# A change to a kernel

A Trainium2 kernel in raw Bass. Each change is traced through the code before it is run; then its result is given, and at the end why.

## The inputs

From the reference program:

~~~python
D_MODEL = 1024
BATCH = 1
SEQ = 512
DEPTH = 2
N_EVEN = (DEPTH + 1) // 2
N_ODD = DEPTH // 2
HG_HEADS = 4
HG_DK = 128
HG_DV = 128
HG_WIDTH = HG_HEADS * HG_DK
HG_CHUNK = 32
CV_CH = D_MODEL - HG_HEADS * HG_DV
CV_K = 31
IN_COLS = 4 * HG_WIDTH + 2 * CV_CH
POOL_WINDOWS = (2, 4, 8, 16)
POOL_GROUPS = len(POOL_WINDOWS)
POOL_CH = D_MODEL // POOL_GROUPS
MEM_LEN = 256
XA_HEADS = 4
XA_DH = D_MODEL // XA_HEADS
D_FF = -(-(8 * D_MODEL) // (3 * 256)) * 256
ALPHA = (2 * DEPTH) ** 0.25
BETA = (8 * DEPTH) ** -0.25
LN_EPS = 1e-5
RMS_EPS = 1e-6
N_A_LAYERS = DEPTH // 2
N_B_LAYERS = DEPTH - N_A_LAYERS
GLA_HEADS = 4
GLA_KEY_DIM = D_MODEL // 2
GLA_VAL_DIM = D_MODEL
GLA_HK = GLA_KEY_DIM // GLA_HEADS
GLA_HV = GLA_VAL_DIM // GLA_HEADS
GLA_GATE_RANK = 16
GLA_GATE_NORM = 16.0
GLA_CHUNK = 64
A_PROJ = 2 * GLA_KEY_DIM + 2 * GLA_VAL_DIM + GLA_GATE_RANK
SWA_HEAD_DIM = 64
SWA_Q_HEADS = D_MODEL // SWA_HEAD_DIM
SWA_GROUP = 8
SWA_KV_HEADS = SWA_Q_HEADS // SWA_GROUP
def setup_inputs(seed=0):
    out = dict(first_inputs(seed))
    for name, value in second_inputs(seed + 1).items():
        if name != "x":
            out[name + "_2"] = value
    return out
def setup_inputs(seed=0):
    import zlib
    import numpy as np
    out = dict(_drawn_inputs(seed))
    spreads = {}
    factors = {'lb_param': 4.502,
     'mem_ln_g': 8.0,
     'mem_ln_b': 3.469,
     'hg_norm_g': 8.0,
     'cv_b': 5.804,
     'cv_ln_g': 8.0,
     'cv_ln_b': 8.0,
     'pool_scale': 6.3,
     'a_onorm_2': 4.872,
     'kv_norm_2': 8.0,
     'b_sinks_2': 35.172,
     'ln_mlp_2': 3.784,
     'ln_final_2': 7.449}
    for name, (base, spread) in spreads.items():
        noise = np.random.default_rng([zlib.crc32(name.encode()), seed]).standard_normal(out[name].shape)
        drawn = base * np.exp(spread * noise) if base else spread * noise
        out[name] = __import__('jax').numpy.asarray(drawn.astype(out[name].dtype))
    for name, factor in factors.items():
        out[name] = (out[name] * factor).astype(out[name].dtype)
    return out
~~~

## The kernel

This version passes the check below. Parts that the changes do not touch are left out, as marked.

~~~python
import math
from contextlib import ExitStack
import numpy as np
import concourse.bass as bass
from concourse import mybir
F32 = mybir.dt.float32
F32R = mybir.dt.float32r
U32 = mybir.dt.uint32
ACT = mybir.ActivationFunctionType
ALU = mybir.AluOpType
AX = mybir.AxisListType
D, T, P = 1024, 512, 128
KT = D // P
TT = T // P
MEM = 256
MT = MEM // P
UNIT = 2048
# ... lines 18 to 20 left out
HEADS = 4
ALPHA = 4.0 ** 0.25
LN_EPS, RMS_EPS = 1e-5, 1e-6
# ... lines 24 to 82 left out
FILL = {}
def plan_banks():
    used, full = [0] * 8, [0] * 8
    def fill(key, bank, unit=None):
        FILL[key] = (bank, used[bank], 0, unit, full[bank] + 1, 0)
        used[bank] += 1
        full[bank] += unit is None
# ... lines 90 to 93 left out
        for key, b, unit in fills:
# ... lines 95 to 107 left out
    def token_pair(stage, p, tiles):
        n = UNITS[stage] + 2 * p + 1
        for t in range(tiles):
            fill((stage, p, t), t if tiles == TT else 2 * (n % 2) + t, n if t == tiles - 1 else None)
    def norm(name, has_mean=True):
        if has_mean:
            fill((name, "mean"), 6)
        fill((name, "sq"), 7)
    def gla():
        for h in range(HEADS + 1):
# ... lines 118 to 131 stand in the diff
            fill((name, "kend", h), 5)
            if filler and filler[2 * h][0] == "mk0":
                pair(*filler[2 * h])
            elif filler:
                token_pair("mv0", h - 2, MT)
            if h:
                fill((name, "ssq", h - 1), 6 + (h - 1) % 2)
            fill((name, "o", h, 0), 6 + h % 2)
            fill((name, "ds", h, 0), 4)
            fill((name, "ds", h, 1), 5)
            if filler and filler[2 * h + 1][0] == "mk0":
                pair(*filler[2 * h + 1])
            fill((name, "ds", h, 2), 4)
            fill((name, "ds", h, 3), 5)
        fill((name, "ssq", HEADS - 1), 6 + (HEADS - 1) % 2)
# ... lines 147 to 154 left out
        def step(h):
            if h < HEADS:
                fill((name, "s", h, 0), 4)
                fill((name, "s", h, 1), 5)
            if h >= 2:
                for d in range(2):
                    fill((name, "o", h - 2, d), 2 * (h % 2) + d)
            if 1 <= h <= HEADS:
                fill((name, "pT", h - 1, 0), 6)
                fill((name, "pT", h - 1, 1), 7)
# ... lines 165 to 277 left out
class Tally:
    def __init__(self, eng, sem):
        self.eng, self.sem, self.n, self.i, self.per = eng, sem, 0, None, 0
    def step(self, ins):
        ins.then_inc(self.sem, 1)
        self.n += 1
        return self.n
    def wait(self, n=None):
        self.eng.wait_ge(self.sem, at(self.i, self.per, self.n if n is None else n))
# ... lines 287 to 295 left out
    def next(self, name, k=1):
        self.n[name] = self.n.get(name, 0) + k
        self.eng.wait_ge(self.sems[name], self.n[name])
# ... lines 299 to 303 left out
    "tile_ready",
# ... lines 305 to 328 left out
def build(nc, x, mem, params, consts, table, w_gk2, sinks, w, out):
    scratch = nc.dram_tensor("rel_scratch", [16, P, 384], F32, kind="Internal").ap()
    with ExitStack() as ctx:
        def sb(stack, name, shape, dt=F32):
            return stack.enter_context(nc.sbuf_tensor(name, shape, dt))
        def new_sem(name):
            return ctx.enter_context(nc.semaphore(name))
# ... lines 336 to 346 left out
        bank_free = [new_sem(f"bank_free{b}") for b in range(8)]
# ... lines 348 to 350 left out
        ident = sb(ctx, "ident", [P, P])
# ... lines 352 to 354 left out
        rtok = sb(ctx, "rtok", [P, TT])
        lbs = sb(ctx, "lbs", [P, 3, 4])
        lbm = sb(ctx, "lbm", [P, 4])
        lb0 = sb(ctx, "lb0", [P, 4])
        lb1 = sb(ctx, "lb1", [P, 4])
        rmax = sb(ctx, "rmax", [P, 2, TT])
        rsum = sb(ctx, "rsum", [P, 2, TT])
        rsnk = sb(ctx, "rsnk", [P, 2, TT])
        rinv = sb(ctx, "rinv", [P, 2, TT])
# ... lines 364 to 370 stand in the diff
        xs = sb(ctx, "xs", [P, KT, T])
        xh = sb(ctx, "xh", [P, KT, T], F32R)
        alias = ExitStack()
        kend_hg = sb(alias, "kend_hg", [P, KT, T])[:, KT // 2:, :]
        alias.close()
        xl = sb(ctx, "xl", [P, KT, T], F32R)
        pTl = sb(alias, "pTl", [P, 2, MT, T], F32R)
        alias.close()
        sum_x = sb(ctx, "sum_x", [P, T])
# ... lines 380 to 429 left out
        spare_lo = sb(spare_mem, "spare_lo", [P, UNIT], F32R)
        vh0 = sb(spare_mem, "vh0", [P, D], F32R)
        values_hi = [vh0, vh1]
        spare_mem.close()
# ... lines 434 to 440 stand in the diff
        mhh = sb(second, "mhh", [P, 2, 2, T], F32R)
        gs = sb(alias, "gs", [P, 8 * 2 * P])
        alias.close()
        mhl = sb(second, "mhl", [P, 2, 2, T], F32R)
        gla_mem = ExitStack()
        gb = sb(gla_mem, "gb", [P, HEADS, T])
        gk = sb(gla_mem, "gk", [P, HEADS, T])
        gq = sb(gla_mem, "gq", [P, HEADS, T])
        gv = sb(gla_mem, "gv", [P, TT, D])
        geb = sb(gla_mem, "geb", [P, T])
        genb = sb(gla_mem, "genb", [P, T])
# ... lines 452 to 457 left out
        gg = sb(gla_mem, "gg", [P, KT, T])
# ... lines 459 to 463 left out
        bias = sb(swa_mem, "bias", [P, 16, 2 * P])
# ... lines 465 to 473 left out
        def bank(key):
            return banks[FILL[key][0]]
        def wait_full(eng, key, i=None):
            b, _, _, unit, n, per = FILL[key]
            if unit is None:
                eng.wait_ge(bank_full[b], at(i, per, n))
            else:
                eng.wait_ge(unit_used, at(i, per, unit + 1))
        def wait_free(eng, key, i=None):
            b, n, per = FILL[key][:3]
            if n:
                eng.wait_ge(bank_free[b], at(i, per, n))
        def wait_drained(eng, key, i=None):
            b, n, per = FILL[key][:3]
            eng.wait_ge(bank_free[b], at(i, per, n + 1))
        def free(ins, key):
            ins.then_inc(bank_free[FILL[key][0]], 1)
        def col(name, k=0):
            c = COL[name] + k
            return prm[:, c:c + 1]
# ... lines 494 to 499 left out
        gated = {"ffn0": True, "ffn1": True, "mlp0": False, "mlp1": False}
        block = ctx.enter_context(nc.Block())
        @block.sync
        def _(sp):
            def load(s, n):
                sp.dma_start(w_raw[:, s, :], w[n, :, :]).then_inc(raw_loaded[s], 16)
            half = UNIT // 2
# ... lines 507 to 511 left out
            sp.dma_start(w_raw[:, 0, half:], w[0, :, half:]).then_inc(raw_loaded[0], 16)
# ... lines 513 to 515 left out
            with sp.Fori(1, N_UNITS // 2) as i:
                for s in range(2):
                    sp.wait_ge(w_lo_ready, i * 2 + (s - 1))
                    sp.dma_start(w_raw[:, s, :], w[bass.ds(i * 2 + s, 1), :, :].rearrange("a p n -> p (a n)"))\
                      .then_inc(raw_loaded[s], 16)
            for k in range(KT):
                sp.wait_ge(sem["out_ready"], k + 1)
                sp.dma_start(out[:, k, :], xs[:, k, :]).then_inc(out_stored, 16)
            sp.wait_ge(out_stored, 16 * KT)
        @block.gpsimd
        def _(pool):
# ... lines 527 to 532 stand in the diff
            pool.dma_start(prm[:, :], params).then_inc(prm_loaded, 16)
            pool.wait_ge(x_loaded[4], 16)
            pool.dma_start(mk[:, :, :], mem).then_inc(mem_loaded, 16)
            const(sum_q[:, :], "scan32", scan32_loaded)
            const(hmask[:, :], "mask32", hmask_loaded)
            const(ident[:, :], "ident", ident_loaded)
# ... lines 539 to 554 left out
            for g in range(8):
                heads = slice(2 * g, 2 * g + 2)
                pool.wait_ge(unit_used, UNITS["mlp0"] + 3 + 2 * g)
                pool.dma_start(scratch[heads, :, :], vt[heads, 0:384].unsqueeze(1).broadcast_to([2, P, 384])).then_inc(vec_stored, 16)
            pool.wait_ge(vec_stored, 8 * 16)
            for g in range(8):
                pool.wait_ge(unit_used, UNITS["mlp0"] + 20 + g)
                shifted = bass.AP(tensor=scratch.tensor, offset=2 * g * P * 384 + 127, ap=[[383, P], [P * 384, 2], [1, 2 * P]])
                pool.dma_start(bias[:, 2 * g:2 * g + 2, :], shifted).then_inc(bias_loaded, 16)
        @block.tensor
        def _(pe):
            seen = Seen(pe, sem)
            def mm(dst, a, b, start, stop):
                return pe.matmul(dst, a, b, start=start, stop=stop)
# ... lines 569 to 572 left out
            def full(ins, key):
                b, _, _, unit, _, _ = FILL[key]
                ins.then_inc(bank_full[b] if unit is None else unit_used, 1)
# ... lines 576 to 579 left out
            def tile_ready(k):
                seen.next("tile_ready")
# ... lines 582 to 692 left out
            def linear_attention(name, chunk, q, k, states, kend, kpad, v_at, dv, filler):
# ... lines 694 to 710 left out
                def open_head(h):
                    seen.next("kq_ready")
                    wait_free(pe, (name, "scores", h))
                    for t in range(TT):
                        a = slice(t * P, (t + 1) * P)
                        last = mm(bank((name, "scores", h))[:, a], k[:, h, a], q[:, h, a], True, True)
                    full(last, (name, "scores", h))
                    wait_free(pe, (name, "kend", h))
                    for t in range(TT):
                        a = slice(t * P, (t + 1) * P)
                        last = pe.transpose(bank((name, "kend", h))[:, a], kend[:, a], ident[:, :])
                    full(last, (name, "kend", h))
                for h in range(HEADS):
# ... lines 724 to 727 left out
                    wait_drained(pe, (name, "scores", h))
# ... lines 729 to 733 left out
                    wait_drained(pe, (name, "kend", h))
                    def state_steps(t):
                        key = (name, "ds", h, t)
                        wait_free(pe, key)
                        for c in range(cpt):
                            if t * cpt + c == T // chunk - 1:
                                break
                            last = mm(bank(key)[:, c * w_:(c + 1) * w_], kpad[:, t, c * P:(c + 1) * P],
                                      v_at(t, h * w_, w_), True, True)
                        full(last, key)
                    def across_chunks(t):
                        wait_drained(pe, (name, "ds", h, t))
                        for c in range(t * cpt, (t + 1) * cpt):
                            if c == 0:
                                continue
                            a = slice(c * chunk, (c + 1) * chunk)
                            for d in range(dv):
                                s = (c % slots) * w_ + d * P
                                end = c == T // chunk - 1
                                last = mm(bank((name, "o", h, d))[:, a], states[:, s:s + P], q[:, h, a], False, end)
                                if end:
                                    full(last, (name, "o", h, d))
                        if t == 1 and filler:
                            last.then_inc(sem["inter_done"], 1)
                    if filler:
# ... lines 759 to 763 left out
                        across_chunks(1)
                        state_steps(3)
                    else:
                        for t in range(TT):
                            state_steps(t)
                        across_chunks(0)
                        across_chunks(1)
                    across_chunks(2)
                    across_chunks(3)
# ... lines 773 to 778 stand in the diff
                        step(j - 2)
                    feature_unit(stage, j, ready=ready if j == 0 else None)
                for s in range(2, steps):
                    step(s)
            def out_tiles(l, tiles):
# ... lines 784 to 837 left out
            def chunks(name, ready):
                U, base, gate = UNITS[name], chunk_base[name], gated[name]
                hh, hl = (fhh, fhl) if gate else (mhh, mhl)
                src = xtile if gate else ytile
# ... lines 842 to 933 left out
            def pool_values(g):
# ... lines 935 to 937 left out
                for half in range(2):
                    wait_free(pe, ("pool", "z", g, half))
# ... lines 940 to 950 left out
            def pool_means(g):
                for half in range(2):
                    wait_drained(pe, ("pool", "z", g, half))
# ... lines 954 to 988 left out
            for m in range(2):
                wait_free(pe, ("gq", 0, m))
# ... lines 991 to 999 left out
                    last = mm3(bank(("gq", 0, m))[:, :], weights(c + 1, k * 256 + m * P, P), xtile(k), k == 0, k == KT - 1)
# ... lines 1001 to 1008 left out
            for t in range(TT):
                last = mm(bank(("r0", "tok"))[:, t:t + 1], rstd[:, t * P:(t + 1) * P], ident[:, 0:1], True, True)
            full(last, ("r0", "tok"))
            pe.wait_ge(wgk_loaded, 16)
            for h in range(HEADS):
                wait_free(pe, ("gkz", h))
                full(mm(bank(("gkz", h))[:, :], wgk[96:128, h * P:(h + 1) * P], glow[96:128, :], True, True), ("gkz", h))
            feature_unit("gk", 0)
            feature_unit("gk", 1)
            for j in range(4):
# ... lines 1019 to 1029 stand in the diff
            def relative_values():
                pe.wait_ge(onehot_loaded, 16)
                pe.wait_ge(table_loaded, 16)
                wait_free(pe, ("vec", 0))
                full(mm(bank(("vec", 0))[0:16, 0:384], tab[:, :], kk[0:33, 0, 0:384], True, True), ("vec", 0))
            def tile_and_sums(name, behind=4):
                def ready(k):
                    tile_ready(k)
# ... lines 1038 to 1141 left out
        def _(act):
            seen = Seen(act, sem)
            steps = Tally(act, act_steps)
            def give(ins, name):
                ins.then_inc(sem[name], 1)
            def split_hi(c, i=None, per=0, ahead=0):
# ... lines 1148 to 1150 left out
                if c in SPARE:
# ... lines 1152 to 1154 left out
                    act.activation(spare_hi[:, :], w_raw[:, c % 2, :], ACT.Copy).then_inc(w_hi_ready, 1)
# ... lines 1156 to 1158 left out
                act.activation(w_hi[:, c % 2, :], w_raw[:, c % 2, :], ACT.Copy).then_inc(w_hi_ready, 1)
            def drain(key, dst, src, func=ACT.Copy, i=None, **kw):
                wait_full(act, key, i)
                free(act.activation(dst, src, func, **kw), key)
            def drain_pair(stage, j, dst, n=T, func=ACT.Copy, **kw):
                for m in range(2):
                    drain((stage, j, m), dst(m), bank((stage, j, m))[:, 0:n], func, **kw)
            def split_low_rank():
                c = UNITS["glr"]
                act.wait_ge(raw_loaded[c % 2], 16 * (c // 2 + 1))
                act.activation(glr_hi[:, :], w_raw[:, c % 2, 0:KT * P], ACT.Copy).then_inc(w_hi_ready, 1)
            def high(k, src, scale=None, dst=None):
                kw = {} if scale is None else {"scale": scale}
                give(act.activation((xh if dst is None else dst)[:, k, :], src, ACT.Copy, **kw), "x_hi")
# ... lines 1173 to 1176 left out
            def inverse_root(dst, name):
                steps.step(act.activation(dst, dst, ACT.Ln))
                steps.wait()
# ... lines 1180 to 1199 left out
            def apply_norm(param, l, then, n, stage=None, between=None):
                def copy_out(j):
# ... lines 1202 to 1204 left out
                    else:
                        f = 512 * "ab".index(stage[3])
                        for t in range(MT * j):
                            drain((stage, 0, t), mv1[:, t * D + f:t * D + f + T], bank((stage, 0, t))[:, :])
                for k in range(KT):
# ... lines 1210 to 1220 left out
                    give(act.activation(xs[:, k, :], xs[:, k, :], ACT.Identity, scale=col(f"{param}_g{l}", k),
                                        bias=col(f"{param}_b{l}", k)), "xn_ready")
# ... lines 1223 to 1245 left out
            def chunks(name, final_squares=True):
# ... lines 1247 to 1251 left out
                def up(tag, c, chunk, i=None):
                    if not (gate and tag == "first"):
                        split_hi(c + 1, i, per)
                    if gate:
                        for m in range(2):
                            key = (name, tag, "g", m)
                            drain(key, sil[:, m, :], bank(key)[:, :], ACT.Silu, i)
                        split_hi(c + 2, i, per)
                    for m in range(2):
                        if gate:
                            wait_drained(act, (name, tag, "u", m), i)
                            src = hid[:, m, :]
                        else:
                            act.wait_ge(sem["hf_ready"], at(i, 4, 2 * (base - 2 * FFN_CHUNKS + chunk) + m + 1))
                            src = hid[:, chunk % 2, m, :]
# ... lines 1267 to 1295 left out
            def linear_attention(name, chunk, b_, eb, kend, kpad, scale, dv, out_tile, filler, last_values, before_last=None):
                def prepare(h):
                    if h == 0:
                        seen.next("b_ready", HEADS)
                    if h:
                        seen.next("kq_ready")
                        wait_full(act, (name, "kend", h - 1))
                    give(act.activation(eb[:, :], b_[:, h, :], ACT.Exp, scale=scale), "eb_ready")
                    give(act.activation(kend[:, :], b_[:, h, :], ACT.Exp, scale=-scale), "eb_ready")
                def unit(j):
                    if filler:
# ... lines 1307 to 1311 left out
                        else:
                            for t in range(MT * (jj % 2)):
                                f = t * D + jj // 2 * T
                                drain((stage, jj // 2, t), mv[:, f:f + T], bank((stage, jj // 2, t))[:, :])
                def finish(h):
                    wait_drained(act, (name, "ssq", h))
                    inverse_root(rstd[:, :], "rstd_ready")
                def outputs(h):
                    for d in range(dv):
                        seen.next("y_ready")
                        high(dv * h + d, out_tile(h, d))
# ... lines 1323 to 1325 left out
                for h in range(HEADS):
# ... lines 1327 to 1351 left out
                    for d in range(dv):
                        drain((name, "o", h, d), out_tile(h, d), bank((name, "o", h, d))[:, :])
                if filler:
                    split_hi(UNITS["mixo"] + 1)
                else:
                    outputs(HEADS - 2)
                finish(HEADS - 1)
# ... lines 1359 to 1364 stand in the diff
                    if j >= 2:
                        step(j - 2)
                    drain_unit(j)
                for s in range(2, steps):
                    step(s)
            def cross_attention(l):
                name = f"xa{l}"
                def step(h):
                    if h >= 2:
                        for mt in range(MT):
                            key = (name, "pT", h - 2, mt)
                            wait_full(act, key)
                            give(act.activation(pT[:, h % 2, mt, :], bank(key)[:, :], ACT.Copy), "pT_hi")
                    if h < MT:
                        if h == 0:
                            wait_drained(act, ("mv1b", 0, 1) if l else ("mv0", 1, 1))
                        give(act.activation(values_hi[h][:, :], values[l][:, h * D:(h + 1) * D], ACT.Copy), "values_hi")
                    if h < HEADS:
                        seen.next("rowmax_ready")
                        for t in range(TT):
                            key = (name, "s", h, t // 2)
                            last = act.activation(pr[:, h % 2, t, :], bank(key)[:, (t % 2) * MEM:(t % 2 + 1) * MEM], ACT.Exp,
                                                  bias=rmax[:, h % 2, t:t + 1], accum_out=rsum[:, h % 2, t:t + 1])
                            if t % 2:
                                free(last, key)
                    if h >= 2:
                        for d in range(2):
                            key = (name, "o", h - 2, d)
                            wait_full(act, key)
                            high(2 * (h - 2) + d, bank(key)[:, :])
# ... lines 1395 to 1405 left out
            act.activation(w_hi[:, 0, UNIT // 2:], w_raw[:, 0, UNIT // 2:], ACT.Copy).then_inc(w_hi_ready, 1)
# ... lines 1407 to 1444 left out
            steps.wait()
# ... lines 1446 to 1450 left out
            def values_out():
                for t in range(TT):
                    drain(("v", 0, t), hv[:, t, :], bank(("v", 0, t))[:, :])
# ... lines 1454 to 1462 left out
            for k in range(4):
                seen.next("zn_ready")
                steps.step(act.activation(cacc[:, k, :], cacc[:, k, :], ACT.Silu, scale=col("cv_g", k), bias=col("cv_lb", k)))
                steps.wait()
# ... lines 1467 to 1469 left out
            for l in range(2):
# ... lines 1471 to 1473 left out
                queries_ahead(lambda j: j and split_hi(UNITS[f"xq{l}"] + j + 1),
                              lambda j: drain_pair(f"xq{l}", j, lambda m: qf[:, 2 * j + m, :], scale=0.0625),
# ... lines 1476 to 1482 left out
                if l == 0:
                    n = UNITS[FILLER["ffnn0"]] + 2
                    seen.skip("tile_ready", POOL_TILES)
                    def values_out(g):
                        for half in range(2):
                            key = ("pool", "z", g, half)
                            drain(key, zt[:, g, 2 * half:2 * half + 2, :],
                                  bank(key)[:, :].rearrange("p (t n) -> p t n", t=2))
                    def scaled(k):
                        seen.next("tile_ready")
# ... lines 1493 to 1529 left out
            for h in range(HEADS):
# ... lines 1531 to 1536 left out
                steps.wait()
                steps.step(act.activation(t, t, ACT.Exp, scale=-1.0))
                steps.wait()
# ... lines 1540 to 1542 left out
            for j in range(4):
                split_hi(UNITS["gg"] + j + 1)
                for m in range(2):
                    wait_drained(act, ("gg", j, m))
# ... lines 1547 to 1550 left out
            def gated_values_out(p):
                for t in range(TT):
                    key = ("gv", p, t)
                    drain(key, gv[:, t, p * T:(p + 1) * T], bank(key)[:, :], scale=rtok[:, t:t + 1])
            split_hi(UNITS["gv"] + 1)
            split_hi(UNITS["gv"] + 2)
# ... lines 1557 to 1564 stand in the diff
            split_hi(UNITS["sk"] + 1)
            for k in range(KT):
                high(k, xs[:, k, :], col("mix2_g1", k), yh)
            split_hi(UNITS["sv"] + 1)
# ... lines 1569 to 1572 left out
            def swa(it):
                if it >= 2:
                    lo = P if it % 2 == 0 else 0
                    for j in range(2):
                        key = ("swa", "pT", it - 2, j)
                        drain(key, spT[:, it % 2, j, lo:T], bank(key)[:, lo:T])
                if it < SWA_ITEMS:
                    hp, nn = it // 2, it % 2
                    for j in range(2):
                        wait_drained(act, ("swa", "s", it, j))
                        for n in range(2):
                            lo = P if 2 * nn + n == 0 else 0
                            s_ = mh[:, it % 2, j, n * 256 + lo:(n + 1) * 256]
                            act.activation(s_, s_, ACT.Exp, scale=-1.0, bias=rmax[:, it % 2, 2 * j + n:2 * j + n + 1],
                                           accum_out=rsum[:, it % 2, 2 * j + n:2 * j + n + 1])
                        h = 2 * hp + j
                        give(act.activation(rsnk[:, it % 2, 2 * j:2 * j + 2], rmax[:, it % 2, 2 * j:2 * j + 2], ACT.Exp,
                                            bias=skb[:, h:h + 1]), "e_ready")
# ... lines 1591 to 1601 left out
            drain(("svT", 0), vt[:, :], bank(("svT", 0))[:, :])
# ... lines 1603 to 1609 left out
        def _(dve):
# ... lines 1611 to 1613 left out
            def give(ins, name):
                ins.then_inc(sem[name], 1)
                made[name] = made.get(name, 0) + 1
# ... lines 1617 to 1633 left out
            def rest(k, src, gain=None, hi=None, lo=None):
                h, l = (xh if hi is None else hi)[:, k, :].bitcast(F32), (xl if lo is None else lo)[:, k, :]
                seen.next("x_hi")
                if gain is None:
                    return dve.tensor_tensor(l, src, h, ALU.subtract)
                return dve.scalar_tensor_tensor(l, src, gain, h, ALU.mult, ALU.subtract)
# ... lines 1640 to 1680 left out
                            give(rest(k, xs[:, k, :], col(gain, k), yh, yl), "tile_ready")
                        sums_behind(k, keys, has_mean, 0 if gain else 1)
                    for k in () if not gain or j == n_units - 1 else (2 * j, 2 * j + 1):
                        give(rest(k, xs[:, k, :], col(gain, k), yh, yl), "tile_ready")
# ... lines 1685 to 1690 left out
            def add(k, key, alpha=None, i=None):
# ... lines 1692 to 1708 left out
            def normalise(name, n, x_at, tiles, then, unit=None, stage=None, split_behind=None, ahead=4):
# ... lines 1710 to 1728 left out
                for k in range(tiles):
                    if k == tiles - 1:
                        wait_drained(dve, key)
                    else:
                        steps.wait(centred[k])
# ... lines 1734 to 1747 left out
                give(rest(k, xs[:, k, :]), "tile_ready")
            def scale_residual():
# ... lines 1750 to 1752 left out
                steps.wait()
# ... lines 1754 to 1819 left out
            def conv_taps(pair):
                done = [0, 0]
                for j in range(TAPS):
                    for m in range(2):
# ... lines 1824 to 1828 left out
                        else:
                            dve.wait_ge(dve_steps, done[m])
                            ins = dve.scalar_tensor_tensor(a, u, wj, a, ALU.mult, ALU.add)
# ... lines 1832 to 1841 left out
            def linear_attention(name, chunk, q, k, b_, eb, kend, mask, states, dv, out_tile, gate_at, gain_at, filler, after_first=None, before_last=None):
# ... lines 1843 to 1846 left out
                def prepare(h):
                    dec = hdec[:, h % 2, 0:nch]
                    seen.next("eb_ready", 2)
                    dve.tensor_tensor(q[:, h, :], q[:, h, :], eb[:, :], ALU.mult)
                    steps.step(dve.tensor_copy(dec, eb[:, :].rearrange("p (c t) -> p c t", t=chunk)[:, :, chunk - 1]))
                    steps.step(dve.tensor_tensor(k[:, h, :], k[:, h, :], kend[:, :], ALU.mult))
                    steps.wait()
                    give(dve.tensor_tensor(kend[:, :].rearrange("p (c t) -> p c t", t=chunk),
                                           k[:, h, :].rearrange("p (c t) -> p c t", t=chunk),
                                           dec.unsqueeze(2).broadcast_to([P, nch, chunk]), ALU.mult), "kq_ready")
# ... lines 1857 to 1860 left out
                def state_steps(h, t):
                    key = (name, "ds", h, t)
                    dec = hdec[:, h % 2, :]
                    wait_full(dve, key)
                    n = min(cpt, nch - 1 - t * cpt)
                    for c in range(n):
                        i = t * cpt + c
                        src = bank(key)[:, c * w_:(c + 1) * w_]
                        to = states[:, ((i + 1) % slots) * w_:((i + 1) % slots + 1) * w_]
                        if t == 2 and c == n - 1 and nch > slots:
                            seen.next("inter_done")
                        if i == 0:
                            ins = dve.tensor_copy(to, src)
                        else:
                            ins = dve.scalar_tensor_tensor(to, states[:, (i % slots) * w_:(i % slots + 1) * w_],
                                                           dec[:, i:i + 1], src, ALU.mult, ALU.add)
                        if c == n - 1:
                            free(ins, key)
                            wait_drained(dve, key)
                        else:
                            steps.step(ins)
                            steps.wait()
                def normed(h):
                    seen.next("rstd_ready")
                    for d in range(dv):
                        o = out_tile(h, d)
                        steps.step(dve.tensor_tensor(o, o, rstd[:, :], ALU.mult))
                        steps.wait()
                        give(dve.scalar_tensor_tensor(o, o, gain_at(h, d), gate_at(h, d), ALU.mult, ALU.mult), "y_ready")
                def outputs(h):
                    for d in range(dv):
                        give(rest(dv * h + d, out_tile(h, d)), "tile_ready")
# ... lines 1893 to 1932 left out
                else:
                    outputs(HEADS - 2)
                mean_square((name, "ssq", HEADS - 1), w_)
                taps(99)
                if before_last:
# ... lines 1938 to 1943 stand in the diff
                    if 2 <= h < HEADS + 2:
                        for mt in range(MT):
                            key = (name, "pT", h - 2, mt)
                            seen.next("pT_hi")
                            free(dve.tensor_tensor(pTl[:, h % 2, mt, :], bank(key)[:, :], pT[:, h % 2, mt, :].bitcast(F32),
                                                   ALU.subtract), key)
                    if 1 <= h <= HEADS:
# ... lines 1951 to 1954 left out
                        steps.wait()
# ... lines 1956 to 1961 left out
                    if h < HEADS:
# ... lines 1963 to 1968 left out
                        steps.wait()
# ... lines 1970 to 1984 left out
                give(rest(k, xs[:, k, :]), "tile_ready")
# ... lines 1986 to 1988 left out
                give(rest(k, xs[:, k, :]), "tile_ready")
            dve.wait_ge(w_hi_ready, 1)
            first_rest(slice(UNIT // 2, UNIT)).then_inc(w_lo_ready, 1)
            for k in range(4, KT):
                give(rest(k, xs[:, k, :]), "tile_ready")
# ... lines 1994 to 1996 left out
            steps.wait()
            steps.step(dve.tensor_tensor(lbm[:, :], lbm[:, :], lbp[:, 2, :], ALU.max))
            steps.wait()
# ... lines 2000 to 2002 left out
            steps.wait()
            steps.step(dve.tensor_tensor(lbm[:, :], lbm[:, :], lbs[:, 2, :], ALU.add))
            steps.wait()
            steps.step(dve.reciprocal(lbm[:, :], lbm[:, :]))
            steps.wait()
            steps.step(dve.tensor_tensor(lb0[:, :], lbs[:, 0, :], lbm[:, :], ALU.mult))
            steps.wait()
# ... lines 2010 to 2020 left out
            def memory_sums():
# ... lines 2022 to 2025 left out
                steps.wait()
# ... lines 2027 to 2030 left out
                steps.wait()
# ... lines 2032 to 2065 left out
            steps.wait()
# ... lines 2067 to 2076 left out
                give(dve.tensor_tensor_scan(hb[:, h, :], sum_q[:, :], hb[:, h, :], 0.0, ALU.mult, ALU.add), "b_ready")
# ... lines 2078 to 2145 left out
                give(dve.tensor_tensor_scan(gb[:, h, :], scan64[:, :], gb[:, h, :], 0.0, ALU.mult, ALU.add), "b_ready")
            for j in range(2):
                split_lo(UNITS["gk"] + j + 1)
                for m in range(2):
                    key = ("gk", j, m)
                    wait_full(dve, key)
                    free(dve.tensor_tensor(gk[:, 2 * j + m, :], bank(key)[:, :], rstd[:, :], ALU.mult), key)
            for j in range(4):
                split_lo(UNITS["gg"] + j + 1)
                for m in range(2):
                    key = ("gg", j, m)
                    wait_full(dve, key)
# ... lines 2158 to 2169 stand in the diff
            wait_full(dve, key)
            free(dve.tensor_scalar(vt[0:16, 0:384], bank(key)[0:16, 0:384], -1.0, None, ALU.mult), key)
            seen.next("rstd_ready")
            chunks("mlp0", False)
            for k in range(KT):
                give(rest(k, xs[:, k, :], col("mix2_g1", k), yh, yl), "tile_ready")
# ... lines 2176 to 2194 left out
            steps.wait()
            dve.wait_ge(bias_loaded, 8 * 16)
            def swa(it):
                if 1 <= it <= SWA_ITEMS:
                    g = it - 1
                    for j in range(2):
# ... lines 2201 to 2203 left out
                        steps.wait()
                        steps.step(dve.reciprocal(d_, d_))
                        steps.wait()
# ... lines 2207 to 2249 left out
def pack_weights(i):
# ... lines 2251 to 2259 left out
    ab, gla, kv = i["ab_w_in"][0], i["a_w_in_2"][0], i["w_kv_2"]
# ... lines 2261 to 2325 left out
~~~

## The check

Each version is built for the chip and then run in the instruction-level simulator with its race detector on. The run must end, and the outputs must be finite and agree with the reference within bounds. A version can fail by a data race, a semaphore race, a deadlock, NaN or inf, wrong values, a read of memory that it has not written, or a refusal by the build. The simulator fills memory that was never written with NaN and refuses most reads of bytes that still belong to an earlier tile.

## Change 1, to the kernel above

~~~diff
--- before.py
+++ after.py
@@ -118,14 +118,13 @@
             if h < HEADS:
                 fill(("gla", "scores", h), 4)
                 fill(("gla", "kend", h), 5)
+                fill(("gla", "o", h, 0), 6)
+                fill(("gla", "o", h, 1), 7)
+                for i in range(2 * TT - 1):
+                    fill(("gla", "ds", h, i), i % 2)
             if h:
-                fill(("gla", "ssq", h - 1), 3)
-            if h == HEADS:
-                break
-            fill(("gla", "o", h, 0), 6)
-            fill(("gla", "o", h, 1), 7)
-            for t in range(TT):
-                fill(("gla", "ds", h, t), t)
+                for d in range(2):
+                    fill(("gla", "oT", h - 1, d), 2 + d)
     def linear_attention(name, filler):
         for h in range(HEADS):
             fill((name, "scores", h), 4)
@@ -364,7 +363,8 @@
         hdec = sb(ctx, "hdec", [P, 2, 16])
         hmask = gmask = sb(ctx, "mask", [P, P])
         nskb = sb(ctx, "nskb", [P, 16])
-        sb(ctx, "row_pad", [P, 120])
+        eps = sb(ctx, "eps", [P, 1])
+        sb(ctx, "row_pad", [P, 119])
         w_raw = sb(ctx, "w_raw", [P, 2, UNIT])
         w_hi = sb(ctx, "w_hi", [P, 2, UNIT], F32R)
         w_lo = sb(ctx, "w_lo", [P, 2, UNIT], F32R)
@@ -434,7 +434,9 @@
         first.close()
         second = ExitStack()
         mh = sb(second, "mh", [P, 2, 2, T])
-        kend_gla = sb(alias, "kend_gla", [P, TT, 2 * P])[:, :, :]
+        kT = sb(alias, "kT", [P, TT * P])
+        osq = sb(alias, "osq", [P, 2, 2 * P])
+        osc = sb(alias, "osc", [P, TT, 2 * P])
         alias.close()
         spT = sb(alias, "spT", [P, 2, 2, T])
         alias.close()
@@ -527,6 +529,7 @@
             def const(dst, name, signal, rows=P):
                 c = CCOL[name]
                 pool.dma_start(dst, consts[0:rows, c:c + dict(CONSTS)[name]]).then_inc(signal, 16)
+            pool.memset(eps[:, :], RMS_EPS)
             pool.memset(ones[:, :], 1.0).then_inc(ones_ready, 1)
             pool.wait_ge(ones_ready, 1)
             pool.memset(cu[:, :, 0:TAPS - 1], 0.0).then_inc(ones_ready, 1)
@@ -773,6 +776,73 @@
                 if filler:
                     square_sum(HEADS - 1)
                 return square_sum
+            def gated_attention():
+                def open_head(h):
+                    seen.next("kq_ready")
+                    wait_free(pe, ("gla", "scores", h))
+                    for t in range(TT):
+                        a = slice(t * P, (t + 1) * P)
+                        last = mm(bank(("gla", "scores", h))[:, a], gk[:, h, a], gq[:, h, a], True, True)
+                    full(last, ("gla", "scores", h))
+                    wait_free(pe, ("gla", "kend", h))
+                    for t in range(TT):
+                        a = slice(t * P, (t + 1) * P)
+                        last = pe.transpose(bank(("gla", "kend", h))[:, a], genb[:, a], ident[:, :])
+                    full(last, ("gla", "kend", h))
+                def within_chunks(h):
+                    wait_drained(pe, ("gla", "scores", h))
+                    for half in range(2):
+                        key = ("gla", "o", h, half)
+                        wait_free(pe, key)
+                        for s in range(2):
+                            t = 2 * half + s
+                            mm(bank(key)[:, s * 2 * P:(s + 1) * 2 * P], sum_x[:, t * P:(t + 1) * P],
+                               gv[:, t, h * 2 * P:(h + 1) * 2 * P], s == 0, False)
+                def state_steps(h, t):
+                    for c in range(2):
+                        if 2 * t + c == 2 * TT - 1:
+                            continue
+                        key = ("gla", "ds", h, 2 * t + c)
+                        b, n = FILL[key][:2]
+                        pe.wait_ge(bank_free[b], n - (t > 0))
+                        r = slice(64 * c, 64 * c + 64)
+                        full(mm(bank(key)[:, (t % 2) * 2 * P:(t % 2 + 1) * 2 * P], kT[r, t * P:(t + 1) * P],
+                                gv[r, t, h * 2 * P:(h + 1) * 2 * P], True, True), key)
+                def across_chunks(h, t):
+                    key = ("gla", "o", h, t // 2)
+                    for c in range(2):
+                        i = 2 * t + c
+                        if i == 0:
+                            continue
+                        wait_drained(pe, ("gla", "ds", h, i - 1))
+                        last = mm(bank(key)[64 * c:64 * c + 64, (t % 2) * 2 * P:(t % 2 + 1) * 2 * P], gq[:, h, i * 64:(i + 1) * 64],
+                                  gs[:, (i % 8) * 2 * P:(i % 8 + 1) * 2 * P], False, t % 2 == 1)
+                    if t % 2:
+                        full(last, key)
+                def feature_major(h):
+                    for half in range(2):
+                        wait_drained(pe, ("gla", "o", h, half))
+                    for d in range(2):
+                        key = ("gla", "oT", h, d)
+                        wait_free(pe, key)
+                        for t in range(TT):
+                            last = pe.transpose(bank(key)[:, t * P:(t + 1) * P], osc[:, t, d * P:(d + 1) * P], ident[:, :])
+                        full(last, key)
+                for h in range(HEADS):
+                    open_head(h)
+                    within_chunks(h)
+                    wait_drained(pe, ("gla", "kend", h))
+                    state_steps(h, 0)
+                    state_steps(h, 1)
+                    if h:
+                        feature_major(h - 1)
+                    across_chunks(h, 0)
+                    state_steps(h, 2)
+                    across_chunks(h, 1)
+                    state_steps(h, 3)
+                    across_chunks(h, 2)
+                    across_chunks(h, 3)
+                return feature_major
             def queries_ahead(stage, step, steps, ready):
                 for j in range(4):
                     if j >= 2:
@@ -1019,11 +1089,11 @@
                 feature_unit("gg", j)
             for j in range(4):
                 token_half("gv", j // 2, j % 2, xtile, TT)
-            head_squares = linear_attention("gla", 64, gq, gk, gs, genb, kend_gla, lambda t, c, n: gv[:, t, c:c + n], 2, None)
+            last_head = gated_attention()
             def head_tile(k):
+                if k == 2:
+                    last_head(HEADS - 1)
                 tile_ready(k)
-                if k == 1:
-                    head_squares(HEADS - 1)
             for j in range(3):
                 feature_unit("go", j, ready=head_tile if j == 0 else None)
             last_unit("go", 3)
@@ -1359,6 +1429,49 @@
                 if before_last:
                     before_last()
                 outputs(HEADS - 1)
+            def gated_attention(last_values):
+                def prepare(h):
+                    if h == 0:
+                        seen.next("b_ready", HEADS)
+                    if h:
+                        seen.next("kq_ready")
+                        wait_full(act, ("gla", "kend", h - 1))
+                    give(act.activation(geb[:, :], gb[:, h, :], ACT.Exp, scale=1.0 / 16.0), "eb_ready")
+                    give(act.activation(genb[:, :], gb[:, h, :], ACT.Exp, scale=-1.0 / 16.0), "eb_ready")
+                def scaled_rows(h, half):
+                    key = ("gla", "o", h, half)
+                    r = rinv[:, h % 2, 2 * half:2 * half + 2]
+                    wait_full(act, key)
+                    for s in range(2):
+                        t = 2 * half + s
+                        last = act.activation(osq[:, s, :], bank(key)[:, s * 2 * P:(s + 1) * 2 * P], ACT.Square,
+                                              accum_out=rsum[:, h % 2, t:t + 1])
+                    steps.step(last)
+                    steps.wait()
+                    steps.step(act.activation(r, rsum[:, h % 2, 2 * half:2 * half + 2], ACT.Ln, scale=1.0 / (2 * P), bias=eps[:, :]))
+                    steps.wait()
+                    steps.step(act.activation(r, r, ACT.Exp, scale=-0.5))
+                    steps.wait()
+                    for s in range(2):
+                        t = 2 * half + s
+                        last = act.activation(osc[:, t, :], bank(key)[:, s * 2 * P:(s + 1) * 2 * P], ACT.Copy,
+                                              scale=rinv[:, h % 2, t:t + 1])
+                    free(last, key)
+                def outputs(h):
+                    for d in range(2):
+                        wait_drained(act, ("gla", "oT", h, d))
+                        high(2 * h + d, mh[:, h % 2, d, :])
+                prepare(0)
+                last_values()
+                for h in range(HEADS):
+                    drain(("gla", "kend", h), kT[:, :], bank(("gla", "kend", h))[:, :])
+                    if h + 1 < HEADS:
+                        prepare(h + 1)
+                    if h:
+                        outputs(h - 1)
+                    scaled_rows(h, 0)
+                    scaled_rows(h, 1)
+                outputs(HEADS - 1)
             def queries_ahead(split, drain_unit, step, steps):
                 for j in range(4):
                     split(j)
@@ -1557,8 +1670,7 @@
             gated_values_out(0)
             split_hi(UNITS["gv"] + 3)
             split_hi(UNITS["gv"] + 4)
-            linear_attention("gla", 64, gb, geb, genb, kend_gla, 1.0 / 16.0, 2, lambda h, d: mh[:, h % 2, d, :], None,
-                             lambda: gated_values_out(1))
+            gated_attention(lambda: gated_values_out(1))
             residual(pair_keys("go"), UNITS["go"], 4, None, gain="mlp2_g0")
             rms_stats("r1")
             chunks("mlp0")
@@ -1938,6 +2050,60 @@
                     before_last()
                 normed(HEADS - 1)
                 outputs(HEADS - 1)
+            def gated_attention():
+                def prepare(h):
+                    dec = hdec[:, h % 2, 0:8]
+                    seen.next("eb_ready", 2)
+                    dve.tensor_tensor(gq[:, h, :], gq[:, h, :], geb[:, :], ALU.mult)
+                    steps.step(dve.tensor_copy(dec, geb[:, :].rearrange("p (c t) -> p c t", t=64)[:, :, 63]))
+                    steps.step(dve.tensor_tensor(gk[:, h, :], gk[:, h, :], genb[:, :], ALU.mult))
+                    steps.wait()
+                    give(dve.tensor_tensor(genb[:, :].rearrange("p (c t) -> p c t", t=64),
+                                           gk[:, h, :].rearrange("p (c t) -> p c t", t=64),
+                                           dec.unsqueeze(2).broadcast_to([P, 8, 64]), ALU.mult), "kq_ready")
+                def state_steps(h, t):
+                    for c in range(2):
+                        i = 2 * t + c
+                        if i == 2 * TT - 1:
+                            continue
+                        key = ("gla", "ds", h, i)
+                        src = bank(key)[:, (t % 2) * 2 * P:(t % 2 + 1) * 2 * P]
+                        to = gs[:, ((i + 1) % 8) * 2 * P:((i + 1) % 8 + 1) * 2 * P]
+                        wait_full(dve, key)
+                        if i == 0:
+                            free(dve.tensor_copy(to, src), key)
+                        else:
+                            wait_drained(dve, ("gla", "ds", h, i - 1))
+                            free(dve.scalar_tensor_tensor(to, gs[:, (i % 8) * 2 * P:(i % 8 + 1) * 2 * P], hdec[:, h % 2, i:i + 1],
+                                                          src, ALU.mult, ALU.add), key)
+                def gated(h):
+                    for d in range(2):
+                        key = ("gla", "oT", h, d)
+                        wait_full(dve, key)
+                        free(dve.scalar_tensor_tensor(mh[:, h % 2, d, :], bank(key)[:, :], col("onorm", d), gg[:, 2 * h + d, :],
+                                                      ALU.mult, ALU.mult), key)
+                def outputs(h):
+                    for d in range(2):
+                        give(rest(2 * h + d, mh[:, h % 2, d, :]), "tile_ready")
+                prepare(0)
+                for h in range(HEADS):
+                    key = ("gla", "scores", h)
+                    wait_full(dve, key)
+                    free(dve.copy_predicated(sum_x[:, :].rearrange("p (t s) -> p t s", t=TT),
+                                             gmask[:, :].bitcast(U32).unsqueeze(1).broadcast_to([P, TT, P]),
+                                             bank(key)[:, :].rearrange("p (t s) -> p t s", t=TT)), key)
+                    state_steps(h, 0)
+                    state_steps(h, 1)
+                    if h:
+                        gated(h - 1)
+                    if h + 1 < HEADS:
+                        prepare(h + 1)
+                    state_steps(h, 2)
+                    state_steps(h, 3)
+                    if h:
+                        outputs(h - 1)
+                gated(HEADS - 1)
+                outputs(HEADS - 1)
             def cross_attention(l):
                 name = f"xa{l}"
                 def step(h, unit=None):
@@ -2158,12 +2324,10 @@
                     free(dve.tensor_tensor(gg[:, 2 * j + m, :], bank(key)[:, :], rstd[:, :], ALU.mult), key)
             dve.memset(sum_x[:, :], 0.0)
             dve.wait_ge(gmask_loaded, 16)
-            give(dve.memset(kend_gla, 0.0), "kpad_ready")
             for j in range(4):
                 split_lo(UNITS["gv"] + j + 1)
             seen.next("gate_ready")
-            linear_attention("gla", 64, gq, gk, gb, geb, genb, gmask[:, :], gs, 2, lambda h, d: mh[:, h % 2, d, :],
-                             lambda h, d: gg[:, 2 * h + d, :], lambda h, d: col("onorm", d), None)
+            gated_attention()
             residual(pair_keys("go"), UNITS["go"], 4, False, gain="mlp2_g0")
             mean_square(("r1", "sq"), D)
             key = ("vec", 0)
~~~

### Trace

1. Hunks in diff order.
- Bank plan: per head, scores go to bank 4, kend to 5, o halves to 6 and 7, seven ds fills alternate between banks 0 and 1, and oT fills go to 2 and 3. ssq is gone.
- SBUF: `eps` [P,1] is added and `row_pad` goes from 120 to 119.
- Aliases: `kend_gla` becomes `kT`, `osq`, `osc`, under `mhh`.
- Pool: `pool.memset(eps[:, :], RMS_EPS)`.
- PE, ACT and DVE: a `gated_attention` each, with token-major o, row scaling on ACT, and a transpose back.
- PE `head_tile`: the last head moves from k == 1 to k == 2.
- DVE: the `kpad_ready` memset is removed.

2. Space. `kT` is 512*4 = 2048 bytes, `osq` 2*256*4 = 2048, `osc` 4*256*4 = 4096, 8192 in all. `mhh` is 2*2*512*4 = 8192, so the aliases fit under it exactly. `eps` plus `row_pad` is 120 floats, as before.

3. Is `eps` written before ACT reads it? The memset carries no increment, but `pool.memset(ones[:, :], 1.0).then_inc(ones_ready, 1)` follows it. The Trainium skill's GPSIMD page says a core finishes its share of one instruction before starting the next, and that completion needs all cores, so `ones_ready` covers `eps`. The line chaining ACT to `ones_ready` is left out; the read comes far later, in `gated_attention`.

4. Layout. The scores matmul gives [key token, query token], masked into `sum_x`. `mm(..., sum_x[:, t*P..], gv[:, t, 256 cols])` gives [query, 256]. A ds matmul has K = 64 (`kT[r]`, `gv[r]`) and gives [128, 256]. The across matmul uses 64 columns of `gq` as stationary and lands on partitions 64c to 64c+63. Shapes and partition starts 0 and 64 are legal, and the values mean what they should.

5. Accumulation bits in an o bank. s = 0 starts with True and clears the whole bank; s = 1 has start False, finds clear bits and overwrites its 256 columns. The across matmuls then add. No second start occurs inside a group, so the sums hold. Each `feature_major` transpose writes its own columns and accumulates nothing.

6. States. For i = 0, slot 1 is a copy. For i = 3, slot 4 = slot 3 * dec + src, after `wait_drained(dve, ("gla", "ds", h, i - 1))`. The last is i = 6, slot 7. PE reads slot i after ds i-1 is drained. In the next head, slot 1 is rewritten only after ds(h+1,0) is full, and PE issues that after every across of head h; matmuls complete in program order. Closed.

7. `kT` and `osc` reuse. ACT overwrites `kT` for head h+1 after `scaled_rows(h, 1)` has waited for o(h,1), which follows all ds matmuls of head h. `scaled_rows(h+1, 0)` rewrites `osc` after o(h+1,0) is full, and PE issues that after `feature_major(h)`. Both are ordered by `wait_full(act, key)`.

8. `gv`. Heads 0 and 1 need columns 0 to 511, drained by `gated_values_out(0)` before `prepare(0)` gives `eb_ready`; PE waits for `kq_ready`, which follows. Heads 2 and 3 need the other half, drained before the kend(0) drain that PE awaits. Ordered.

9. `mh`, `xh`, `xl`. `gated(h)` writes slot h%2, last read by ACT and then by DVE's own `rest` for head h-2; DVE has passed those `x_hi` waits in `outputs(h-2)`, and its `wait_drained` waits in the state steps that follow cover `rest`. `high` follows oT being drained, hence the gv matmuls that read `xh`. Clean.

10. Deadlock at h = 1. PE does ds 0 to 3, then `feature_major(0)`, which needs ACT's `scaled_rows(0)`; that needs only head 0's across. DVE takes ds 0 to 3, then `gated(0)`, then `prepare(2)`. ACT gives `eb_ready` for head 2 before `outputs(0)`. No cycle. At k = 2 of go unit 0, oT(3) needs banks 2 and 3. Go unit 0 must not hold them; the old code placed ssq(3) in bank 3 at k = 1 of the same unit, so that unit cannot have held bank 3. The line giving its banks is left out, but a pair in 0 and 1 fits.

11. Removed signals. `rstd_ready`, `y_ready` and `kpad_ready` lose their giver here together with the takers visible in `linear_attention`; any `kpad_ready` wait line is unseen. `tile_ready` and `x_hi` stay at 8.

12. Operands. `gated` has one PSUM tensor and one SBUF tensor. The Ln takes an SBUF bias AP. Copy with an AP scale already appears in `gated_values_out`. All are legal.

13. ds banks. `fill(("gla", "ds", h, i), i % 2)` with i = 2t + c puts all c = 0 in bank 0 and all c = 1 in bank 1, which also keeps the two row tiles in separate banks. The wait is `pe.wait_ge(bank_free[b], n - (t > 0))`. Let bank 0 have N frees before head h. ds0 has n = N and waits N; it writes columns 0:256. ds2 has n = N+1 and also waits N; it writes columns 256:512. ds4 has n = N+2, waits N+1 (ds0 freed) and writes 0:256. ds6 waits N+2. Are bytes overwritten early? No: each half is freed before its reuse.

14. Is the bank itself kept to one engine? PE issues ds0 (bank 0), ds1 (bank 1), ds2 (bank 0), ds3 (bank 1) with no wait on DVE between. DVE passes `wait_full` on ds0 and runs `tensor_copy(to, src)` from bank 0, columns 0:256, all 128 partitions. Nothing orders that read against PE's write of ds2 into the same bank and quadrants. ds1 against ds3 in bank 1 is the same, and so is ds2's read against ds4's write. The Trainium skill's PSUM page says that a TensorE write and a VectorE access to one bank and quadrant at the same time collide even at disjoint columns, and that guards must go by bank, not by address. The old scheme waited for the full n per bank, which excluded this; the `- (t > 0)` drops exactly that guard.

15. Timing. While DVE reads 256 elements of ds0, PE has only ds1 to run before ds2, so an overlap is plausible, and no printed wait forbids it. For the other banks: ACT reads 6 while PE fills 7, and banks 2 to 5 are refilled only under `wait_free`. Those stay exclusive.

16. Weighing. Data flow, counts, layouts and space hold up. The one unclosed place is the half-bank double buffering of ds, an unordered PE write and DVE read in one PSUM bank, met first in head 0 between ds0 and ds2. The remaining chance of passing is that the detector judges by bytes, which are disjoint. The forecast is a reported PSUM bank conflict.

Verdict before the run: it fails with a data race (chance of passing: 40 in 100).

### Result

The version failed with a data race.

~~~text
PsumBankConflict: PSUM bank conflict (core 0): DVE READ(bank0) and the earlier PE WRITE(bank0) both use PSUM bank 0, partitions 0-31, and nothing orders them: the earlier instruction is PE instruction #6493 and engine DVE is only synchronized with PE instructions through #6491.
Prior Instruction I-5048 :  PE Matmult wait:S[bank_free0]>=53 out=[dt.float32@bank0_set+256:[[512, 128], [1, 256]]] in=[dt.float32@gv_set+1024:[[4096, 64], [1, 256]], dt.float32@kT_set+128:[[512, 64], [1, 128]]] start_tensor_calc=True stop_tensor_calc=True tile_size=(64, 128) tile_position=(0, 0)  update:S[bank_full0]++1
Current Instruction I-11148 : DVE TensorCopy wait:S[bank_full0]>=54 out=[dt.float32@gs_set+256:[[2048, 128], [1, 256]]] in=[dt.float32@bank0_set:[[512, 128], [1, 256]]]  update:S[bank_free0]++1
~~~

## Trying a fix

Step 14 found it. PE #6493 is ds2 of head 0 (`kT_set+128`, bank 0 at +256), admitted by `bank_free0` >= 53, while DVE's copy of ds0, after `bank_full0` >= 54, knows PE only to #6491. The PE wait must cover the full `n`.

~~~diff
--- before.py
+++ after.py
@@ -804,6 +804,5 @@
                             continue
                         key = ("gla", "ds", h, 2 * t + c)
-                        b, n = FILL[key][:2]
-                        pe.wait_ge(bank_free[b], n - (t > 0))
+                        wait_free(pe, key)
                         r = slice(64 * c, 64 * c + 64)
                         full(mm(bank(key)[:, (t % 2) * 2 * P:(t % 2 + 1) * 2 * P], kT[r, t * P:(t + 1) * P],
~~~

With `wait_free`, ds2 waits for the free of ds0, ds3 for ds1 and so on, so DVE reads and PE writes of banks 0 and 1 alternate. DVE's state steps need only the matching ds matmul and the previous state, never a later PE instruction, so no cycle appears. Bank counts, columns and space stay as they are. The risk left is a fault hidden behind this one, in left-out bank assignments or in the new partial-partition accumulation. Chance of passing: 83 in 100.

The patched version passed the check.

The pass confirms that the full wait removes the conflict and that nothing behind it fails; the patched version was not run on a chip. It is a cure, made at the wait at fault. It gives up PE issuing each ds matmul of a head, from ds2 on, ahead of DVE's read of the one two before it. The fills in `plan_banks` are another place: more banks for ds, with oT moved off 2 and 3, could keep some of that lead.

## Why change 1 failed

The deciding rule, in the Trainium skill's PSUM page and in the message alike, is that PSUM is guarded by bank and quadrant, so disjoint columns do not help. On trn2 that page reports an error and mostly wrong reads for such overlap, so a run on the chip can go wrong too. Before the change each ds step of a head had a bank of its own, `t`, behind `wait_free(pe, key)`.

The trace in hindsight. Step 14 decided it, and step 16 places it in head 0. Step 10's claim about the banks of go unit 0 rested on a left-out line and an inference from the old ssq fill; the patched version keeps oT in banks 2 and 3 and ends without a deadlock, which bears the claim out. Steps 3 and 11 also left unseen lines open: the patched version keeps the `eps` memset and still leaves out the `kpad_ready` memset, and the simulator met no fault there. The further pairs in step 14, ds1 with ds3 and ds2 with ds4, were not run to a message, and the patch orders both. The doubt in step 16, that the detector judges by bytes, is settled: it names bank and partitions.

To carry over. When a change double-buffers two halves of one PSUM bank by loosening a wait on the bank's free count, check whether two different engines can access the two halves in one quadrant with nothing ordering them, because disjoint columns of a bank and quadrant still collide. Here it is a TensorE write against a VectorE read.
